# A change to a kernel

A Trainium2 kernel in raw Bass. Each change is traced through the code before it is run; then its result is given, and at the end why.

## The inputs

From the reference program:

~~~python
D_MODEL = 1024
BATCH = 1
SEQ = 256
DEPTH = 2
PLE_DIM = 256
EPS = 1e-6
N_ATTN_HEADS = 8
N_BUCKETS = 32
MAX_DISTANCE = 128
SC_WIDTH = D_MODEL // 2
CONV_WIDTH = 3
SWA_HEADS = N_ATTN_HEADS
SWA_KV_HEADS = 2
SWA_HEAD_DIM = (D_MODEL // 2) // SWA_HEADS
SWA_WINDOW = 128
SWA_BLOCK = 128
SWA_Q_WIDTH = SWA_HEADS * SWA_HEAD_DIM
SWA_KV_WIDTH = SWA_KV_HEADS * SWA_HEAD_DIM
D_IN_EVEN = 3 * SC_WIDTH + SWA_Q_WIDTH + 2 * SWA_KV_WIDTH
MOBA_HEADS = N_ATTN_HEADS
MOBA_HEAD_DIM = D_MODEL // MOBA_HEADS
MOBA_BLOCK = 256
MOBA_TOPK = 3
MOBA_Q_CHUNK = 32
D_FF = ((8 * D_MODEL // 3 + 127) // 128) * 128
N_EXPERTS = 8
TOP_K = 2
D_FF_EXPERT = 7 * D_MODEL // 2
N_EVEN = (DEPTH + 1) // 2
N_ODD = DEPTH // 2
kernel_name = "hybrid_conv_swa_moba_moe_trunk"
_drawn_inputs = setup_inputs
def setup_inputs(seed: int = 0) -> dict:
    key = jax.random.key(seed)
    ks = iter(jax.random.split(key, 40))
    f32 = jnp.float32
    def dense(shape, fan_in):
        return jax.random.normal(next(ks), shape, f32) * (fan_in ** -0.5)
    def gain(shape):
        return 1.0 + 0.05 * jax.random.normal(next(ks), shape, f32)
    return {
        "x": jax.random.normal(next(ks), (BATCH, SEQ, D_MODEL), f32),
        "p": jax.random.normal(next(ks), (DEPTH, BATCH, SEQ, PLE_DIM), f32),
        "rel_bias": 0.5 * jax.random.normal(next(ks), (N_BUCKETS, N_ATTN_HEADS), f32),
        "final_norm": gain((D_MODEL,)),
        "e_norm_mix": gain((N_EVEN, D_MODEL)),
        "e_w_in": dense((N_EVEN, D_MODEL, D_IN_EVEN), D_MODEL),
        "e_conv_w": dense((N_EVEN, CONV_WIDTH, SC_WIDTH), CONV_WIDTH),
        "e_sinks": 0.5 * jax.random.normal(next(ks), (N_EVEN, SWA_HEADS), f32),
        "e_w_out": dense((N_EVEN, SC_WIDTH + SWA_Q_WIDTH, D_MODEL), SC_WIDTH + SWA_Q_WIDTH),
        "e_norm_ffn": gain((N_EVEN, D_MODEL)),
        "e_ffn_gate": dense((N_EVEN, D_MODEL, D_FF), D_MODEL),
        "e_ffn_up": dense((N_EVEN, D_MODEL, D_FF), D_MODEL),
        "e_ffn_down": dense((N_EVEN, D_FF, D_MODEL), D_FF),
        "e_norm_ple": gain((N_EVEN, D_MODEL)),
        "e_ple_gate": dense((N_EVEN, D_MODEL, D_MODEL), D_MODEL),
        "e_ple_proj": dense((N_EVEN, PLE_DIM, D_MODEL), PLE_DIM),
        "o_norm_mix": gain((N_ODD, D_MODEL)),
        "o_w_qkv": dense((N_ODD, D_MODEL, 3 * D_MODEL), D_MODEL),
        "o_w_o": dense((N_ODD, D_MODEL, D_MODEL), D_MODEL),
        "o_norm_ffn": gain((N_ODD, D_MODEL)),
        "o_router": dense((N_ODD, D_MODEL, N_EXPERTS), D_MODEL),
        "o_exp_gate": dense((N_ODD, N_EXPERTS, D_MODEL, D_FF_EXPERT), D_MODEL),
        "o_exp_up": dense((N_ODD, N_EXPERTS, D_MODEL, D_FF_EXPERT), D_MODEL),
        "o_exp_down": dense((N_ODD, N_EXPERTS, D_FF_EXPERT, D_MODEL), D_FF_EXPERT),
        "o_norm_ple": gain((N_ODD, D_MODEL)),
        "o_ple_gate": dense((N_ODD, D_MODEL, D_MODEL), D_MODEL),
        "o_ple_proj": dense((N_ODD, PLE_DIM, D_MODEL), PLE_DIM),
    }
def setup_inputs(seed=0):
    import zlib
    import numpy as np
    out = dict(_drawn_inputs(seed))
    spreads = {}
    factors = {'e_sinks': 4.742, 'o_norm_ple': 66.872, 'e_norm_ple': 3.262, 'o_norm_mix': 2.96}
    for name, (base, spread) in spreads.items():
        noise = np.random.default_rng([zlib.crc32(name.encode()), seed]).standard_normal(out[name].shape)
        drawn = base * np.exp(spread * noise) if base else spread * noise
        out[name] = jnp.asarray(drawn.astype(out[name].dtype))
    for name, factor in factors.items():
        out[name] = (out[name] * factor).astype(out[name].dtype)
    return out
~~~

## The kernel

This version passes the check below. Parts that the changes do not touch are left out, as marked.

~~~python
from contextlib import ExitStack
import numpy as np
import concourse.bass as bass
from concourse import mybir
F32 = mybir.dt.float32
F32R = mybir.dt.float32r
I32 = mybir.dt.int32
U32 = mybir.dt.uint32
ALU = mybir.AluOpType
ACT = mybir.ActivationFunctionType
AX = mybir.AxisListType.X
P = 128
SEQ, D, HEADS, BUCKETS, PLE = 256, 1024, 8, 32, 256
TT = SEQ // P
KC = D // P
EPS = 1e-6
HALF = 512
# ... lines 18 to 24 left out
EXPERTS, TOP_K, D_FFE = 8, 2, 3584
BLOCKS = D_FFE // HALF
EXTRA = 3
JOBS = EXPERTS + EXTRA
TILE = 2048
RAW, SPLIT = 6, 3
Q0_T, KV_T, CONV_T = 0, 2, 3
OUT0_T = 9
FFN_T = 13
PLE0_T = FFN_T + 3 * PAIRS
QKV_T = PLE0_T + 5
OUT1_T = QKV_T + 3 * HEADS // 2
# ... lines 37 to 42 left out
C_BEFORE = 4 * P
C_EIDX = C_BEFORE + EXPERTS * EXPERTS
# ... lines 45 to 59 left out
    for layer, reach in ((0, SWA_WINDOW), (1, SEQ)):
# ... lines 61 to 65 left out
def trunk(nc, x, p, rel_bias, final_norm, e_norm_mix, e_w_in, e_conv_w, e_sinks, e_w_out,
# ... lines 67 to 74 left out
    with ExitStack() as ctx:
        def sb(name, shape, dt=F32):
            return ctx.enter_context(nc.sbuf_tensor(name, shape, dt))
        def sem(name):
            return ctx.enter_context(nc.semaphore(name))
# ... lines 80 to 83 left out
        xn = sb("xn", [P, TT, D])
        x_hi = sb("x_hi", [P, KC, SEQ], F32R)
        x_lo = sb("x_lo", [P, KC, SEQ], F32R)
# ... lines 87 to 94 left out
        gain = sb("gain", [P, D])
        gainT = sb("gainT", [P, KC, 6])
# ... lines 97 to 104 left out
        rstd = sb("rstd", [P, TT])
# ... lines 106 to 112 left out
        hg = work[:, 4 * D:6 * D].rearrange("p (t n) -> p t n", t=TT)
# ... lines 114 to 155 left out
        E = EXPERTS
        R = lambda a, n: route[:, a:a + n]
        logit = R(0, 16).rearrange("p (t e) -> p t e", t=TT)
        top, negtop = R(16, 2), R(24, 2)
# ... lines 160 to 171 left out
        tmp2 = R(888, 128).rearrange("p (t e f) -> p t e f", t=TT, e=E)
        before = cst[:, C_BEFORE:C_EIDX].rearrange("p (e f) -> p e f", e=E)
# ... lines 174 to 176 left out
        mine = R(704, 32).rearrange("p (k t e) -> p k t e", k=TOP_K, t=TT)
# ... lines 178 to 182 left out
        bank = [ctx.enter_context(nc.psum_tensor(f"bank{i}", [P, HALF], F32)) for i in range(8)]
        tile_loaded = [sem(f"tile_loaded{i}") for i in range(RAW)]
        hi_made, lo_made, tile_used = sem("hi_made"), sem("lo_made"), sem("tile_used")
        x_loaded, cst_loaded = [sem("x_loaded0"), sem("x_loaded1")], sem("cst_loaded")
        diag_in_loaded, aux_loaded = sem("diag_in_loaded"), sem("aux_loaded")
        gain_rows_loaded, gain_loaded = sem("gain_rows_loaded"), sem("gain_loaded")
        gainT_ready, gainT_made = sem("gainT_ready"), sem("gainT_made")
        rstd_made, rdiag_made = sem("rstd_made"), sem("rdiag_made")
        rrow_ready, rrow_made, rows_scaled = sem("rrow_ready"), sem("rrow_made"), sem("rows_scaled")
# ... lines 192 to 199 left out
        h_ready, squares_made, xn_ready = sem("h_ready"), sem("squares_made"), sem("xn_ready")
# ... lines 201 to 204 left out
        q1_made, k1_made, v1_made = sem("q1_made"), sem("k1_made"), sem("v1_made")
# ... lines 206 to 213 left out
        logits_ready, route_exp_ready, route_exp_made = sem("logits_ready"), sem("route_exp_ready"), sem("route_exp_made")
        chosen_ready, ranks_ready, jobs_ready = sem("chosen_ready"), sem("ranks_ready"), sem("jobs_ready")
        pick_made, gather_ready, xg_hi_made, xg_lo_made = sem("pick_made"), sem("gather_ready"), sem("xg_hi_made"), sem("xg_lo_made")
# ... lines 217 to 225 left out
        y_stored, y_rows_stored, y_gathered = sem("y_stored"), sem("y_rows_stored"), sem("y_gathered")
# ... lines 227 to 232 stand in the diff
            eng.wait_ge(count_ready, 1)
            return eng.value_load(job_int[0:1, EXTRA + 1:EXTRA + 2], min_val=EXPERTS - 1, max_val=JOBS - 1)
        def at(k, j=None, b=None):
# ... lines 236 to 253 left out
        QUARTERS = [(half, t) for half in range(2) for t in range(TT)]
        BANKS = [2 * t + half for half, t in QUARTERS]
# ... lines 256 to 259 left out
        def _(sp):
            def load(n, src, slot=None):
                if slot is not None or n >= RAW:
                    sp.wait_ge(lo_made, n - RAW + 1)
                slot = n % RAW if slot is None else slot
                sp.dma_start(raw[:, slot].rearrange("p (c n) -> p c n", c=src.shape[1]), src)\
                  .then_inc(tile_loaded[slot], 16)
            def cols_of(w, c0, n, k0=0, k=KC):
                return w[k0 * P:(k0 + k) * P, c0:c0 + n].rearrange("(c p) n -> p c n", p=P)
# ... lines 269 to 286 left out
            with sp.Fori(0, (PAIRS - 1) // 2) as r:
                for u in range(2):
                    i = 1 + u + 2 * r
                    for part, src in enumerate((gate_v[i], up_v[i], down_v[i - 1])):
                        n = FFN_T + 2 + 3 * u + part
                        load(n + 6 * r, src, slot=n % RAW)
            load(PLE0_T - 1, down_v[PAIRS - 1])
            load(PLE0_T, rows_of(e_ple_proj[0], 0))
# ... lines 295 to 301 stand in the diff
            eg = o_exp_gate[0].rearrange("e (c p) (b n) -> e b p c n", p=P, n=HALF)
            eu = o_exp_up[0].rearrange("e (c p) (b n) -> e b p c n", p=P, n=HALF)
            ed = o_exp_down[0].rearrange("e (i c p) n -> e i p c n", p=P, c=2)
            halves = tuple(enumerate(((eg, 0), (eg, 4), (eu, 0), (eu, 4))))
            def first(e, j, k):
# ... lines 307 to 345 left out
        def _(pool):
# ... lines 347 to 365 left out
            def link(ins):
                ins.then_inc(pool_step, 1)
                steps[0] += 1
                pool.wait_ge(pool_step, steps[0])
# ... lines 370 to 395 left out
            def find_rows():
# ... lines 397 to 405 left out
                for k in range(TOP_K):
                    pool.tensor_tensor(picked[:, k], mine[:, k], home, ALU.mult)
                    ins = pool.tensor_tensor(gated[:, k], mine[:, k], gate, ALU.mult)
                link(ins)
                for k in range(TOP_K):
                    sum_experts((gated[:, k], gate_of[:, k].unsqueeze(2)), (picked[:, k], rows[:, k].unsqueeze(2)))
                pool.tensor_scalar(row_of[:, :, :], rows, -1.0, None, ALU.add).then_inc(rows_made, 1)
            def route_rows():
                pool.wait_ge(xg_zeroed, 16)
# ... lines 415 to 420 stand in the diff
                        pool.indirect_dma_start(xg_dram, bass.IndirectOffsetOnAxis(ap=row_of[:, k, t:t + 1], axis=0),
                                                xn[:, t], None).then_inc(xg_scattered, 16)
# ... lines 423 to 425 left out
                with pool.Fori(0, last) as j:
                    pool.wait_ge(gather_ready, 2 * j + 2)
# ... lines 428 to 432 left out
                for k in range(TOP_K):
                    for t in range(TT):
# ... lines 435 to 445 stand in the diff
            load_gain(4)
            pool.wait_ge(x_lo_made, 2 * KC)
            pool.memset(zero_rows, 0.0).then_inc(zero_rows_made, 1)
# ... lines 449 to 462 stand in the diff
            act.dma_start(oh, onehots).then_inc(diag_in_loaded, 16)
            act.dma_start(rel[0:BUCKETS, :], rel_bias).then_inc(diag_in_loaded, 16)
            act.dma_start(rel[BUCKETS:BUCKETS + 1, :], consts[0:1, C_ONES:C_ONES + HEADS]).then_inc(diag_in_loaded, 16)
            act.dma_start(cst[:, :], consts).then_inc(cst_loaded, 16)
            def split(n, slot=None, rounds=None):
                slot = n % RAW if slot is None else slot
                rounds = n // RAW if rounds is None else rounds
                act.wait_ge(tile_loaded[slot], 16 * rounds + 16)
                act.activation(w_hi[:, slot % SPLIT], raw[:, slot], ACT.Copy).then_inc(hi_made, 1)
            def load_table(use, function):
                act.activation(table_probe[:, use:use + 1], cst[0:1, 0:1], function)
            def step(n, slot=None, rounds=None):
                act.wait_ge(tile_used, n + 1)
                split(n + SPLIT if slot is None else None, None if slot is None else (slot + SPLIT) % RAW, rounds)
            def square(i, q):
                half, t = QUARTERS[q] if i else (q % 2, q // 2)
                act.wait_ge(*((h_ready, 4 * (i - 1) + q + 1) if i else (x_loaded[t], 16)))
                at = slice(half * HALF, (half + 1) * HALF)
                act.activation(xn[:, t, at], h[:, t, at], ACT.Square, scale=(2 * D) ** -0.5,
                               accum_out=ssq[:, half, t:t + 1]).then_inc(squares_made, 1)
            def highs(i, half):
                for g in range(2 * half, 2 * half + 2):
                    act.wait_ge(xT_ready, 4 * i + g + 1)
                    for k in range(2 * g, 2 * g + 2):
# ... lines 487 to 509 stand in the diff
                    between()
            def row_of_rstd(use):
                act.wait_ge(rrow_ready, use)
                act.activation(rrow[:, :], bank[2 if use == 1 else 7][:, 0:SEQ], ACT.Copy).then_inc(rrow_made, 1)
            def attention(layer, lead, extra):
                first = layer * HEADS
                def exponentials(hd):
                    a = first + hd
                    s, st = score[:, a % 2], stat[:, a % 2]
                    act.wait_ge(negmax_ready, a + 1)
                    act.activation(s[:, 0:P], s[:, 0:P], ACT.Exp, bias=st[:, 1, 0:1], accum_out=st[:, 2, 0:1])
                    if layer == 0:
                        act.activation(st[:, 3, :], st[:, 1, :], ACT.Exp, bias=sink[:, hd:hd + 1])
                    act.activation(s[:, P:DIAGS], s[:, P:DIAGS], ACT.Exp, bias=st[:, 1, 1:2],
                                   accum_out=st[:, 2, 1:2]).then_inc(exp_made, 1)
                def output(hd):
                    act.wait_ge(oT_ready, first + hd + 1)
                    dst, src = head_out(layer, hd, m_hi)
                    act.activation(dst, src, ACT.Copy).then_inc(oT_hi_made, 1)
                if layer == 1:
                    lead()
                exponentials(0)
                exponentials(1)
                if layer == 0:
# ... lines 534 to 546 stand in the diff
                act.wait_ge(tile_loaded[n], 16)
                for dst, src in zip(by_group(w_hi[:, n], True), by_group(raw[:, n], False)):
                    ins = act.activation(dst, src, ACT.Copy)
                ins.then_inc(hi_made, 1)
# ... lines 551 to 560 left out
            act.activation(v0, bank[5][:, 0:SEQ].rearrange("p (t n) -> p t n", t=TT), ACT.Copy).then_inc(kv0_made, 1)
            split(KV_T + SPLIT)
            act.wait_ge(taps_ready, 1)
            act.activation(conv_w[:, :], bank[1][:, 0:12], ACT.Copy).then_inc(taps_made, 1)
            for l in range(2):
                act.wait_ge(pT_ready, l + 1)
                act.activation(p_hi[:, l], bank[6 + l][:, :].rearrange("p (c t) -> p c t", c=2), ACT.Copy).then_inc(p_hi_made, 1)
            act.activation(r_hi[:, :, :], r_raw[:, :, :], ACT.Copy).then_inc(r_hi_made, 1)
# ... lines 569 to 576 stand in the diff
                if part == 0:
                    if i:
                        act.wait_ge(conv_made, 1)
                    act.activation(c_sb, bank[(3 * i) % 4][:, :].rearrange("p (j t) -> p j t", j=2), ACT.Copy).then_inc(c_made, 1)
                if part == 2:
                    act.wait_ge(conv_made, i + 1)
                    act.activation(m_hi[:, 2 * i:2 * i + 2], conv_a, ACT.Copy).then_inc(conv_hi_made, 1)
# ... lines 584 to 600 left out
            with act.Fori(0, (PAIRS - 1) // 2) as r:
                for u in range(2):
                    n = FFN_T + 2 + 3 * u
                    ffn_up(n + 6 * r, 1 + u + 2 * r, 1 - u, n % RAW, (rounds(n) + r, rounds(n + 1) + r))
# ... lines 605 to 613 stand in the diff
                          zero_rows.unsqueeze(1).broadcast_to((P, EXTRA + 1, D))).then_inc(y_stored, 16)
            for i in range(3):
                step(PLE0_T + i)
# ... lines 617 to 621 left out
            def qkv_tile(i):
                act.wait_ge(tile_used, QKV_T + i + 1)
                if i == 2:
# ... lines 625 to 631 stand in the diff
                    for t in range(TT):
                        act.activation(v1[:, t, pair * 2 * P:(pair + 1) * 2 * P], bank[i % 4][:, t * SEQ:(t + 1) * SEQ], ACT.Copy,
                                       scale=rstd[:, t:t + 1]).then_inc(v1_made, 1)
# ... lines 635 to 644 left out
            step(OUT1_T + 2)
# ... lines 646 to 651 stand in the diff
                               bias=route[:, 24 + t:25 + t]).then_inc(route_exp_made, 1)
            load_table(3, ACT.Silu)
# ... lines 654 to 661 stand in the diff
            def st(k, j=None, b=None):
                n = MOE_T + k
                r = (n + SPLIT) // RAW
# ... lines 665 to 675 left out
            def block(b, j=None, y=False):
# ... lines 677 to 689 left out
                silu_of()
# ... lines 691 to 700 stand in the diff
# ... lines 701 to 725 left out
# ... lines 726 to 732 stand in the diff
                cols = slice(half * HALF, (half + 1) * HALF)
                act.activation(xn[:, t, cols], hg[:, t, cols], ACT.Copy, scale=rstd[:, t:t + 1]).then_inc(early_out, 1)
        PASSES = ((0, 1), (1, 0), (0, 0))
        @block.tensor
        def _(pe):
            def three(dst, stat_hl, mov_hl, start, stop, tick=None):
                for i, (a, b) in enumerate(PASSES):
                    mm = pe.matmul(dst, stat_hl[a], mov_hl[b], start=start and i == 0, stop=stop and i == 2)
                if tick is not None:
                    mm.then_inc(tick, 1)
            def w_tile(slot, n):
                return [w[:, slot % SPLIT].rearrange("p (c n) -> p c n", n=n) for w in (w_hi, w_lo)]
            def both(pair, *at):
                return [t[at] for t in pair]
            XHL, MHL = (x_hi, x_lo), (m_hi, m_lo)
            ALL = slice(None)
            def wait_tile(n):
                pe.wait_ge(lo_made, n + 1)
# ... lines 751 to 776 left out
            def token_tile(n, b, first, cols, tick):
                w = w_tile(n, 2 * P)
                for t in range(TT):
                    for k in range(KC):
# ... lines 781 to 790 stand in the diff
                    if norm is not None and pos == 0:
                        wait_chunks(norm, 1)
                    for kk in chunks:
                        three(bank[b0 + b][:, :], both(a, ALL, c0 + kk, slice(t * P, (t + 1) * P)),
                              both(w, ALL, kk, slice(half * HALF, (half + 1) * HALF)),
                              start and kk == 0, stop and kk == 1,
                              None if kk == 0 else tile_used if b == 3 else sum_ready if last else None)
            def turn_x(i, half):
                for g in range(2 * half, 2 * half + 2):
                    pe.wait_ge(*((h_ready, 4 * (i - 1) + 2 * half + 2) if i else (xn_ready, 2 * half + 2)))
                    for k in range(2 * g, 2 * g + 2):
                        for t in range(TT):
                            at = k % 2 * SEQ + t * P
                            mm = pe.transpose(bank[TURN_BANKS[i][g]][:, at:at + P], (h if i else xn)[:, t, k * P:(k + 1) * P], ident)
                    mm.then_inc(xT_ready, 1)
# ... lines 806 to 809 left out
            def attention(layer, qT_of, kT_of, v_of, lead, extra, out_tile):
                def scores(hd):
                    a = layer * HEADS + hd
                    b = bank[4 + a % 2]
                    if hd >= 2:
                        pe.wait_ge(negmax_ready, a - 1)
                    if layer == 1:
                        pe.wait_ge(q1_made, hd // 2 + 1)
                        pe.wait_ge(k1_made, hd // 2 + 1)
                    q, k = qT_of(hd), kT_of(hd)
                    pe.matmul(b[:, 0:P], q[:, 0:P], k[:, 0:P], start=True, stop=True)
                    pe.matmul(b[:, P:DIAGS], q[:, P:SEQ], k, start=True, stop=True).then_inc(scores_ready, 1)
                def output(hd):
                    a = layer * HEADS + hd
                    if layer == 1:
                        pe.wait_ge(v1_made, 2 * (hd // 2) + 2)
                    pe.wait_ge(probT_made, a + 1)
                    if hd:
                        pe.wait_ge(oT_lo_made, a)
                    o = head_out(layer, hd, m_hi)[1]
                    v, pT = v_of(hd), probT[:, hd % 2]
                    pe.matmul(o[:, 0:P], v[0], pT[:, 0:P], start=True, stop=True)
                    pe.matmul(o[:, P:SEQ], v[0], pT[:, P:2 * P], start=True, stop=False)
                    pe.matmul(o[:, P:SEQ], v[1], pT[:, 2 * P:DIAGS], start=False, stop=True).then_inc(oT_ready, 1)
# ... lines 834 to 836 left out
                scores(1)
                if layer == 0:
                    lead()
# ... lines 840 to 856 stand in the diff
                pe.matmul(bank[2 + l][0:HEADS, 0:DIAGS], rel[:, :], oh[:, l * DIAGS:(l + 1) * DIAGS],
# ... lines 858 to 879 left out
            w = w_tile(KV_T, 2 * P)
            for k in range(KC):
                three(bank[4][:, 0:SEQ], both(w, ALL, k, slice(0, P)), both(XHL, ALL, k), k == 0, k == KC - 1)
# ... lines 883 to 900 stand in the diff
# ... lines 901 to 941 left out
            with pe.Fori(0, (PAIRS - 1) // 2) as r:
                for u in range(2):
# ... lines 944 to 949 left out
# ... lines 950 to 969 stand in the diff
                            between=(lambda: row_of_rstd(2)) if i == 1 else None)
                else:
                    wait_tile(QKV_T + i)
                    token_tile(QKV_T + i, i % 4, 0, 2 * P, tile_used)
            def out_tile(i, chunks=(0, 1)):
                if i == 0:
                    pe.wait_ge(q1_made, 4)
                    pe.wait_ge(k1_made, 4)
                    pe.wait_ge(v1_made, 8)
                pe.wait_ge(oT_lo_made, HEADS + 2 * i + 1 + chunks[-1])
                down_tile(OUT1_T + i, MHL, 2 * i, 0, i == 0, i == 3, last=i == 3, chunks=chunks,
                          before={3: lambda: turn_x(4, 0)} if (i, chunks) == (3, (1,)) else None)
# ... lines 982 to 1019 left out
# ... lines 1020 to 1026 stand in the diff
                                       pick[:, t], start=t == 0, stop=t == TT - 1)
                    if c % 4 == 3:
                        mm.then_inc(gather_ready, 1)
# ... lines 1030 to 1112 left out
        def _(ve):
            steps = [0]
            def link(ins):
                ins.then_inc(vec_step, 1)
                steps[0] += 1
                ve.wait_ge(vec_step, steps[0])
            def split(n, slot=None):
                slot = n % RAW if slot is None else slot % RAW
                ve.wait_ge(hi_made, n + 1)
                ve.tensor_tensor(w_lo[:, slot % SPLIT], raw[:, slot], w_hi[:, slot % SPLIT], ALU.subtract).then_inc(lo_made, 1)
# ... lines 1123 to 1137 left out
            def rstd_diag():
                for t in range(TT):
                    ve.tensor_scalar(rdiag[:, t * P:(t + 1) * P], ident, rstd[:, t:t + 1], None, ALU.mult).then_inc(rdiag_made, 1)
            def lows(i, halves=(0, 1)):
                for k in [4 * half + c for half in halves for c in range(4)]:
                    ve.wait_ge(x_hi_made, KC * i + k // 2 * 2 + 2)
                    src = bank[TURN_BANKS[i][k // 2]][:, (k % 2) * SEQ:(k % 2 + 1) * SEQ]
                    ve.scalar_tensor_tensor(out=x_lo[:, k, :], in0=src, scalar=gainT[:, k, i:i + 1], in1=x_hi[:, k, :],
# ... lines 1146 to 1157 stand in the diff
                        ins = ve.scalar_tensor_tensor(out=at, in0=src, scalar=rstd[:, t:t + 1], in1=at, op0=ALU.mult, op1=ALU.add)
                    else:
                        ins = ve.tensor_tensor(at, at, src, ALU.add)
                    ins.then_inc(h_ready, 1)
            def attention(layer, scale, lead, extra):
                first = layer * HEADS
                def maxima(hd):
# ... lines 1165 to 1182 left out
                def output(hd):
                    ve.wait_ge(oT_hi_made, first + hd + 1)
                    dst, src = head_out(layer, hd, m_lo)
                    ve.tensor_tensor(dst, src, head_out(layer, hd, m_hi)[0], ALU.subtract).then_inc(oT_lo_made, 1)
# ... lines 1187 to 1192 left out
                for hd in range(HEADS):
# ... lines 1194 to 1196 left out
                    if layer == 0:
                        link(ve.tensor_tensor(st[:, 2], st[:, 2], st[:, 3], ALU.add))
                    link(ve.reciprocal(st[:, 4], st[:, 2]))
# ... lines 1200 to 1208 stand in the diff
            ve.memset(cu[:, :, 0:2], 0.0).then_inc(memsets_done, 1)
            for l in range(2):
                ve.wait_ge(diag_ready, l + 1)
                ve.tensor_copy(diag[:, l * DIAGS:(l + 1) * DIAGS], bank[2 + l][0:HEADS, 0:DIAGS]).then_inc(diag_copied, 1)
            for t in range(TT):
                ve.wait_ge(x_loaded[t], 16)
            def split_q(n):
                ve.wait_ge(hi_made, n + 1)
                for dst, src, hi in zip(by_group(w_lo[:, n], True), by_group(raw[:, n], False), by_group(w_hi[:, n], True)):
                    ins = ve.tensor_tensor(dst, src, hi, ALU.subtract)
# ... lines 1219 to 1232 left out
            for l in range(2):
                ve.wait_ge(p_hi_made, l + 1)
                ve.tensor_tensor(p_lo[:, l], bank[6 + l][:, :].rearrange("p (c t) -> p c t", c=2), p_hi[:, l],
                                 ALU.subtract).then_inc(p_lo_made, 1)
            ve.wait_ge(r_hi_made, 1)
            ve.tensor_tensor(r_lo[:, :, :], r_raw[:, :, :], r_hi[:, :, :], ALU.subtract).then_inc(r_lo_made, 1)
            ve.wait_ge(aux_loaded, 80)
            ve.wait_ge(taps_made, 1)
            ve.wait_ge(memsets_done, 2)
# ... lines 1242 to 1249 stand in the diff
                ps = bank[n % 4][:, :].rearrange("p (j t) -> p j t", j=2)
                if part == 1:
                    ve.wait_ge(c_made, i + 1)
                    link(ve.tensor_tensor(cu[:, 2 * i:2 * i + 2, 2:SEQ + 2], c_sb, ps, ALU.mult))
                    for tap in range(3):
                        for j in range(2):
                            src, w = cu[:, 2 * i + j, tap:tap + SEQ], conv_w[:, 4 * tap + 2 * i + j:4 * tap + 2 * i + j + 1]
                            if tap == 0:
                                ins = ve.tensor_scalar(conv_y[:, j], src, w, None, ALU.mult)
                            else:
                                ins = ve.scalar_tensor_tensor(out=conv_y[:, j], in0=src, scalar=w, in1=conv_y[:, j],
# ... lines 1261 to 1309 left out
            def embed(l, proj):
                for q, (half, t) in enumerate(QUARTERS):
                    b = 2 * t + half
                    ve.wait_ge(sig_made, 4 * l + q + 1)
                    ve.tensor_tensor(sig[:, b], sig[:, b], proj(b), ALU.mult).then_inc(gated_made, 1)
# ... lines 1315 to 1320 stand in the diff
            for i in range(3):
                split(PLE0_T + i + SPLIT)
# ... lines 1323 to 1327 left out
            link(ve.tensor_scalar(q_scale[:, :], rstd[:, :], MOBA_D ** -0.5, None, ALU.mult))
# ... lines 1329 to 1337 stand in the diff
                split(QKV_T + i + SPLIT)
            def beside1(hd):
                for i in qkv_beside(hd):
                    scale_k(i)
                if hd >= HEADS - 2:
                    split(OUT1_T + hd - HEADS + 2 + SPLIT)
# ... lines 1344 to 1363 stand in the diff
            ve.wait_ge(chosen_ready, 1)
            ve.wait_ge(route_exp_made, 2)
            link(ve.tensor_tensor(ex, ex, chosen, ALU.mult))
# ... lines 1367 to 1374 left out
            def share_routes():
# ... lines 1376 to 1380 left out
                for t in range(TT):
                    ve.tensor_scalar(jobs[:, 0:E, 0, t], pos1[:, t], -1.0, None, ALU.add)
                    ins = ve.tensor_scalar(gate[:, t], ex[:, t], rden[:, t:t + 1], None, ALU.mult)
                link(ins)
                for t in range(TT):
                    ve.tensor_copy(jobs[:, 0:E, 1, t], gate[:, t]).then_inc(ranked, 1)
            def gated_picks(j):
                ve.tensor_copy(job[:, :, :, :], jobs[:, bass.ds(j, 1), :, :]).then_inc(job_read, 1)
                ve.wait_ge(job_read, 1)
# ... lines 1390 to 1398 stand in the diff
            def scattered():
                for q, (half, t) in enumerate(QUARTERS):
                    ve.wait_ge(scatter_ready, q + 1)
                    at = h[:, t, half * HALF:(half + 1) * HALF]
                    ve.tensor_tensor(at, at, bank[4 + 2 * t + half][:, :], ALU.add).then_inc(h_ready, 1)
# ... lines 1404 to 1415 left out
            def hidT_of(count, hi=hidT_hi, low=hidT_lo):
                ve.wait_ge(hidT_hi_made, count)
                ve.tensor_tensor(low, bank[2][:, :].rearrange("p (c t) -> p c t", c=4), hi, ALU.subtract).then_inc(hidT_lo_made, 1)
            def block(b, j=None):
# ... lines 1420 to 1424 left out
                hidT_of(b if j is None else BLOCKS * j + b)
# ... lines 1426 to 1434 stand in the diff
                lo(k)
# ... lines 1436 to 1457 left out
            lows(5)
# ... lines 1459 to 1464 stand in the diff
        "e_norm_ffn", "e_ffn_gate", "e_ffn_up", "e_ffn_down", "e_norm_ple", "e_ple_gate", "e_ple_proj",
        "o_norm_mix", "o_w_qkv", "o_w_o", "o_norm_ffn", "o_router", "o_exp_gate", "o_exp_up", "o_exp_down",
# ... lines 1467 to 1479 left out
~~~

## The check

Each version is built for the chip and then run in the instruction-level simulator with its race detector on. The run must end, and the outputs must be finite and agree with the reference within bounds. A version can fail by a data race, a semaphore race, a deadlock, NaN or inf, wrong values, a read of memory that it has not written, or a refusal by the build. The simulator fills memory that was never written with NaN and refuses most reads of bytes that still belong to an earlier tile. The race detector takes semaphore waits and drains, with what follows from them, as order. Queue order serves between TensorE's matmuls and transposes, except in the row-tile case below; on another engine it does not order a compute instruction's write after an earlier compute instruction's read, whatever the distance. It also counts as data races, when nothing orders them, two engines on one PSUM bank and 32-partition quadrant, reads included; two matmuls from different row tiles of one tiling mode into one bank and quadrant; and two Pool instructions in which different Q7 cores both read or both write the same 16 partitions, the cores being counted from each operand's start partition. A wait on an engine's compute instruction covers its earlier compute instructions. Most reads of SBUF or PSUM bytes last written under another tensor's name are refused, padding included.

## Change 1, to the kernel above

~~~diff
--- before.py
+++ after.py
@@ -227,6 +227,8 @@
         out_stored = sem("out_stored")
         sum_ready = sem("sum_ready")
         h_weighted, early_out, late_out = sem("h_weighted"), sem("early_out"), sem("late_out")
+        tied = sem("tied")
+        rows_weighted = sem("rows_weighted")
         gates_made, proj_ready = sem("gates_made"), sem("proj_ready")
         block = ctx.enter_context(nc.Block())
         def last_job(eng):
@@ -295,7 +297,7 @@
             for i in range(4):
                 load(PLE0_T + 1 + i, rows_of(e_ple_gate[0], i))
             for i in range(3 * HEADS // 2):
-                load(QKV_T + i, cols_of(o_w_qkv[0], i % 3 * D + i // 3 * 2 * P, 2 * P))
+                load(QKV_T + i, cols_of(o_w_qkv[0], (1, 0, 2)[i % 3] * D + i // 3 * 2 * P, 2 * P))
             for i in range(4):
                 load(OUT1_T + i, rows_of(o_w_o[0], i))
             load(PROJ1_T, rows_of(o_ple_proj[0], 0))
@@ -415,6 +417,12 @@
                 pool.wait_ge(ranked, 1 + TT)
                 rank_experts()
                 find_rows()
+                pool.wait_ge(gain_loaded, 16)
+                pool.wait_ge(gather_ready, 2)
+                for t in range(TT):
+                    pool.tensor_tensor(xn[:, t], xn[:, t], gain[:, :], ALU.mult).then_inc(rows_weighted, 1)
+                pool.wait_ge(rows_weighted, TT)
+                load_gain(6)
                 pool.wait_ge(rows_made, 1)
                 for k in range(TOP_K):
                     for t in range(TT):
@@ -435,11 +443,6 @@
                         pool.indirect_dma_start(y_of[k][t], None, y_dram,
                                                 bass.IndirectOffsetOnAxis(ap=row_of[:, k, t:t + 1], axis=0))\
                             .then_inc(y_gathered, 16)
-                pool.wait_ge(gain_loaded, 32)
-                for q, (half, t) in enumerate(QUARTERS):
-                    cols = slice(half * HALF, (half + 1) * HALF)
-                    pool.wait_ge(h_ready, 4 * 5 + q + 1)
-                    pool.tensor_tensor(hg[:, t, cols], h[:, t, cols], gain[:, cols], ALU.mult).then_inc(h_weighted, 1)
             def load_gain(i):
                 pool.dma_start(gain[:, :], bass.AP(tensor=gains[i].tensor, offset=gains[i].offset, ap=[[0, P], [1, D]]))\
                     .then_inc(gain_loaded, 16)
@@ -449,14 +452,6 @@
             pool.wait_ge(zero_rows_made, 1)
             pool.dma_start(xg_dram.rearrange("(j p) d -> p j d", p=P),
                            zero_rows.unsqueeze(1).broadcast_to((P, JOBS, D))).then_inc(xg_zeroed, 16)
-            pool.wait_ge(gain_loaded, 16)
-            pool.wait_ge(rstd_made, 5)
-            for t in range(TT):
-                pool.tensor_scalar(xn[:, t], h[:, t], rstd[:, t:t + 1], None, ALU.mult).then_inc(rows_scaled, 1)
-                pool.wait_ge(rows_scaled, 2 * t + 1)
-                pool.tensor_tensor(xn[:, t], xn[:, t], gain[:, :], ALU.mult).then_inc(rows_scaled, 1)
-            pool.wait_ge(rows_scaled, 2 * TT)
-            load_gain(6)
             route_rows()
         @block.scalar
         def _(act):
@@ -487,23 +482,18 @@
                         act.activation(x_hi[:, k, :], bank[TURN_BANKS[i][g]][:, (k % 2) * SEQ:(k % 2 + 1) * SEQ], ACT.Copy,
                                        scale=gainT[:, k, i:i + 1]).then_inc(x_hi_made, 1)
             def norm(i, between):
-                if i in (0, 6):
+                if i == 0:
                     for q in range(4):
                         square(i, q)
-                    if i == 6:
-                        return
                     between()
                     act.wait_ge(gainT_made, 1)
                     highs(i, 0)
                     highs(i, 1)
                     return
                 for half in range(2):
-                    if i != 4:
-                        highs(i, half)
+                    highs(i, half)
                     square(i, 2 * half)
                     square(i, 2 * half + 1)
-                    if i == 4:
-                        highs(i, half)
                     if half == 0 and i != 4:
                         between()
                 if i == 4:
@@ -534,13 +524,15 @@
                     lead()
                 for hd in range(HEADS):
                     extra(hd)
+                    if layer == 1 and hd % 2 and hd + 1 < HEADS:
+                        exponentials(hd + 1)
                     if hd:
                         output(hd - 1)
                     act.wait_ge(probT_ready, first + hd + 1)
                     if hd == 0:
                         act.wait_ge(diag_stored, 16)
                     act.activation(probT[:, hd % 2], bank[6][:, 0:DIAGS], ACT.Copy).then_inc(probT_made, 1)
-                    if hd + 2 < HEADS:
+                    if hd + 2 < HEADS and (layer == 0 or hd % 2):
                         exponentials(hd + 2)
                 output(HEADS - 1)
             def split_q(n):
@@ -569,8 +561,8 @@
             def beside(hd):
                 if hd < 4:
                     conv_tile(hd + 2)
-                elif hd % 2:
-                    step(OUT0_T + hd // 2 - 2)
+                elif hd < 6:
+                    step(OUT0_T + hd - 4)
             def conv_tile(n):
                 act.wait_ge(tile_used, CONV_T + n + 1)
                 i, part = n // 3, n % 3
@@ -605,9 +597,11 @@
                     step(n + 2 + 6 * r, (n + 2) % RAW, rounds(n + 2) + r)
             def sigmoids(done, n):
                 act.wait_ge(rstd_made, 3 if done == 2 else 6)
-                for b in BANKS:
+                for q, b in enumerate(BANKS):
                     wait_sum(act, done, b, n)
                     act.activation(sig[:, b], bank[4 + b][:, :], ACT.Sigmoid, scale=rstd[:, b // 2:b // 2 + 1]).then_inc(sig_made, 1)
+                    if done == 4 and q:
+                        square(6, q - 1)
             norm(2, lambda: step(PLE0_T - 1))
             act.wait_ge(zero_rows_made, 1)
             act.dma_start(y_dram[(EXPERTS - 1) * P:, :].rearrange("(j p) d -> p j d", p=P),
@@ -625,7 +619,7 @@
                     act.wait_ge(xg_zeroed, 16)
                     act.wait_ge(y_stored, 16)
                 pair, part = i // 3, i % 3
-                if part == 0:
+                if part == 1:
                     act.activation(q1T[:, 2 * pair:2 * pair + 2], bank[i % 4][:, :].rearrange("p (j t) -> p j t", j=2),
                                    ACT.Copy).then_inc(q1_made, 1)
                 if part == 2:
@@ -646,6 +640,9 @@
             norm(4, lambda: step(OUT1_T + 3))
             act.wait_ge(logitT_ready, 1)
             act.activation(logitT, bank[4][0:EXPERTS, 0:SEQ], ACT.Copy).then_inc(logitT_made, 1)
+            act.wait_ge(rstd_made, 5)
+            for t in range(TT):
+                act.activation(xn[:, t], h[:, t], ACT.Copy, scale=rstd[:, t:t + 1]).then_inc(rows_scaled, 1)
             act.wait_ge(route_exp_ready, 1)
             for t in range(TT):
                 act.activation(route[:, 32 + 8 * t:40 + 8 * t], route[:, 8 * t:8 * t + 8], ACT.Exp,
@@ -654,8 +651,13 @@
             def projected(b):
                 act.wait_ge(*((tile_used, PROJ1_T + 1) if b == 3 else (proj_ready, b + 1)))
                 act.activation(proj1[:, b], bank[b][:, :], ACT.Copy).then_inc(proj_made, 1)
-            def gathered(j, halves=(0, 1)):
-                for half in halves:
+            def gathered_first(half):
+                act.wait_ge(gather_ready, half + 1)
+                for c in range(4):
+                    act.activation(x_hi[:, 4 * half + c, 0:P], bank[4 + half][:, c * P:(c + 1) * P], ACT.Copy,
+                                   scale=gainT[:, 4 * half + c, 4:5]).then_inc(xg_hi_made, 1)
+            def gathered(j):
+                for half in range(2):
                     act.wait_ge(gather_ready, 2 * j + (half + 1))
                     act.activation(x_hi[:, 4 * half:4 * half + 4, 0:P],
                                    bank[4 + half][:, :].rearrange("p (c t) -> p c t", c=4), ACT.Copy).then_inc(xg_hi_made, 1)
@@ -691,10 +693,10 @@
                 hidT_of(hid)
                 st(0, j, b)
                 st(1, j, b)
-            gathered(0, (0,))
+            gathered_first(0)
             projected(0)
             projected(1)
-            gathered(0, (1,))
+            gathered_first(1)
             step(PROJ1_T)
             projected(2)
             projected(3)
@@ -726,7 +728,7 @@
             norm(5, lambda: step(n - 1, (GATE1_T - 1) % RAW, (GATE1_T - 1 + SPLIT) // RAW + (JOB_TILES // RAW) * nj))
             step(n, GATE1_T % RAW, (GATE1_T + SPLIT) // RAW + (JOB_TILES // RAW) * nj)
             sigmoids(4, n + 3)
-            norm(6, None)
+            square(6, 3)
             act.wait_ge(h_weighted, 2)
             act.wait_ge(rstd_made, 7)
             for half, t in QUARTERS[:2]:
@@ -781,10 +783,10 @@
                         three(bank[b][:, t * cols:(t + 1) * cols], both(XHL, ALL, k, slice(t * P, (t + 1) * P)),
                               both(w, ALL, k, slice(first, first + cols)), k == 0, k == KC - 1,
                               tick if (t, k) == (TT - 1, KC - 1) else None)
-            def down_tile(n, a, c0, b0, start, stop, slot=None, last=False, norm=None, chunks=(0, 1), before=None):
+            def down_tile(n, a, c0, b0, start, stop, slot=None, last=False, norm=None, chunks=(0, 1), before=None, banks=BANKS):
                 wait_tile(n)
                 w = w_tile(n if slot is None else slot, D)
-                for pos, b in enumerate(BANKS):
+                for pos, b in enumerate(banks):
                     t, half = b // 2, b % 2
                     if before is not None and pos in before:
                         before[pos]()
@@ -840,17 +842,24 @@
                 for hd in range(HEADS):
                     a = layer * HEADS + hd
                     extra(hd)
+                    if layer == 1 and hd % 2 and hd + 1 < HEADS:
+                        scores(hd + 1)
                     if hd:
                         output(hd - 1)
                     pe.wait_ge(probs_ready, a + 1)
                     for c in range(3):
                         mm = pe.transpose(bank[6][:, c * P:(c + 1) * P], score[:, a % 2, c * P:(c + 1) * P], ident)
                     mm.then_inc(probT_ready, 1)
-                    if hd + 2 < HEADS:
+                    if hd + 2 < HEADS and (layer == 0 or hd % 2):
                         scores(hd + 2)
-                out_tile(2)
-                output(HEADS - 1)
-                out_tile(3, (0,))
+                if layer == 0:
+                    out_tile(3, (0,), BANKS[:2])
+                    output(HEADS - 1)
+                    out_tile(3, (0,), BANKS[2:])
+                else:
+                    out_tile(2)
+                    output(HEADS - 1)
+                    out_tile(3, (0,))
                 out_tile(3, (1,))
             pe.wait_ge(diag_in_loaded, 48)
             for l in range(2):
@@ -883,18 +892,20 @@
             token_tile(KV_T, 5, P, P, tile_used)
             def group(hd):
                 return slice(SWA_D * (hd // 4), SWA_D * (hd // 4) + SWA_D)
-            def out_tile(i, chunks=(0, 1)):
+            def out_tile(i, chunks=(0, 1), banks=BANKS):
                 if i == 0:
                     pe.wait_ge(conv_lo_made, 2)
                 if i >= 2:
                     pe.wait_ge(oT_lo_made, 4 * i - 6 + 2 * chunks[-1])
                 down_tile(OUT0_T + i, MHL, 2 * i, 0, i == 0, i == 3, last=i == 3, chunks=chunks,
-                          before={3: lambda: turn_x(1, 0)} if (i, chunks) == (3, (1,)) else None)
+                          before={3: lambda: turn_x(1, 0)} if (i, chunks) == (3, (1,)) else None, banks=banks)
             def beside(hd):
                 if hd < 4:
                     conv_tile(hd + 2)
+                elif hd < 6:
+                    out_tile(hd - 4)
                 else:
-                    out_tile(hd // 2 - 2, (hd % 2,))
+                    out_tile(2, (hd % 2,))
             def conv_tile(n):
                 if n == 1:
                     pe.wait_ge(taps_made, 1)
@@ -950,20 +961,33 @@
                     acc_down(n + 2 + 6 * r, HHL[u], n + 2, False)
             pe.wait_ge(hid_lo_made, PAIRS)
             acc_down(PLE0_T - 1, HHL[(PAIRS - 1) % 2], PLE0_T - 1, True)
+            def gate_by_bank(n, at):
+                for g in range(2):
+                    wait_tile(n + g)
+                for b in BANKS:
+                    t, half = b // 2, b % 2
+                    for g in range(2):
+                        w = w_tile(at + g, D)
+                        for kk in range(2):
+                            three(bank[4 + b][:, :], both(XHL, ALL, 4 + 2 * g + kk, slice(t * P, (t + 1) * P)),
+                                  both(w, ALL, kk, slice(half * HALF, (half + 1) * HALF)), False, (g, kk) == (1, 1),
+                                  None if kk == 0 else tile_used if b == 3 else sum_ready if g == 1 else None)
             def gate(i, n, at, before=None):
-                for g in range(4):
+                for g in range(4 if i == 2 else 2):
                     if i == 2 and g == 0:
                         wait_chunks(i, KC - 1)
                     down_tile(n + g, XHL, 2 * g, 4, g == 0, g == 3, at + g, last=g == 3, norm=i if g == 0 else None,
                               before=before if g == 0 else None)
                     if g == 0:
                         wait_chunks(i, KC - 1)
+                if i == 5:
+                    gate_by_bank(n + 2, at + 2)
             down_tile(PLE0_T, (p_hi[:, 0], p_lo[:, 0]), 0, 0, True, True, before={0: lambda: turn_x(2, 0), 2: lambda: turn_x(2, 1)})
             gate(2, PLE0_T + 1, PLE0_T + 1)
             turn_x(3, 0)
             def qkv_tile(i):
                 if i >= 4:
-                    made, each = ((q1_made, 1), (k1_made, 1), (v1_made, 2))[(i - 4) % 3]
+                    made, each = ((k1_made, 1), (q1_made, 1), (v1_made, 2))[(i - 4) % 3]
                     pe.wait_ge(made, each * ((i - 4) // 3 + 1))
                 if i % 3 < 2:
                     up_tile(QKV_T + i, i % 4, norm=None if i else 3,
@@ -1020,7 +1044,7 @@
             pe.matmul(bank[5][:, 16:24], ones, chosen[1], start=False, stop=True).then_inc(ranks_ready, 1)
             def gather_first():
                 pe.wait_ge(pick_made, TT)
-                pe.wait_ge(rows_scaled, 2 * TT)
+                pe.wait_ge(rows_scaled, TT)
                 for c in range(KC):
                     for t in range(TT):
                         mm = pe.matmul(bank[4 + c // 4][:, (c % 4) * P:(c % 4 + 1) * P], xn[:, t, c * P:(c + 1) * P],
@@ -1146,12 +1170,11 @@
                                             op0=ALU.mult, op1=ALU.subtract).then_inc(x_lo_made, 1)
             def last_norm():
                 rsqrt(6)
-                ve.wait_ge(h_weighted, 4)
                 for half, t in QUARTERS[2:]:
                     at = slice(half * HALF, (half + 1) * HALF)
                     ve.tensor_scalar(xn[:, t, at], hg[:, t, at], rstd[:, t:t + 1], None, ALU.mult).then_inc(late_out, 1)
-            def add_banks(first, done, n):
-                for half, t in QUARTERS:
+            def add_banks(first, done, n, quarters=QUARTERS):
+                for half, t in quarters:
                     wait_sum(ve, done, 2 * t + half, n)
                     at, src = h[:, t, half * HALF:(half + 1) * HALF], bank[first + 2 * t + half][:, :]
                     if done == 1:
@@ -1200,9 +1223,11 @@
                     ve.tensor_scalar(s[:, 0:P], s[:, 0:P], st[:, 4, 0:1], None, ALU.mult)
                     ve.tensor_scalar(s[:, P:DIAGS], s[:, P:DIAGS], st[:, 4, 1:2], None, ALU.mult).then_inc(probs_ready, 1)
                     extra(hd)
+                    if layer == 1 and hd % 2 and hd + 1 < HEADS:
+                        maxima(hd + 1)
                     if hd:
                         output(hd - 1)
-                    if hd + 2 < HEADS:
+                    if hd + 2 < HEADS and (layer == 0 or hd % 2):
                         maxima(hd + 2)
                 output(HEADS - 1)
             ve.memset(zeros_r[:, :].bitcast(F32), 0.0).then_inc(memsets_done, 1)
@@ -1242,8 +1267,8 @@
             def beside(hd):
                 if hd < 4:
                     conv_tile(hd + 2)
-                elif hd % 2:
-                    split(OUT0_T + hd // 2 - 2 + SPLIT)
+                elif hd < 6:
+                    split(OUT0_T + hd - 4 + SPLIT)
             def conv_tile(n):
                 i, part = n // 3, n % 3
                 ve.wait_ge(tile_used, CONV_T + n + 1)
@@ -1315,6 +1340,10 @@
                     ve.wait_ge(gated_made, 4 * l + q + 1)
                     at = h[:, t, half * HALF:(half + 1) * HALF]
                     ve.tensor_tensor(at, at, sig[:, b], ALU.add).then_inc(h_ready, 1)
+                    if l == 1:
+                        ve.wait_ge(h_ready, 4 * 5 + q + 1)
+                        cols = slice(half * HALF, (half + 1) * HALF)
+                        ve.tensor_tensor(hg[:, t, cols], at, gain[:, cols], ALU.mult).then_inc(h_weighted, 1)
             lows(2)
             split(PLE0_T - 1 + SPLIT)
             rsqrt(2)
@@ -1329,9 +1358,9 @@
             split(PLE0_T + 4 + SPLIT)
             def scale_k(i):
                 pair, part = i // 3, i % 3
-                if part == 1:
+                if part == 0:
                     ve.wait_ge(tile_used, QKV_T + i + 1)
-                    if i == 1:
+                    if i == 0:
                         ve.wait_ge(rrow_made, 2)
                     ve.tensor_tensor(k1T[:, 2 * pair:2 * pair + 2], bank[i % 4][:, :].rearrange("p (j t) -> p j t", j=2),
                                      rrow[:, :].unsqueeze(1).broadcast_to((P, 2, SEQ)), ALU.mult).then_inc(k1_made, 1)
@@ -1344,20 +1373,23 @@
             scale_k(0)
             scale_k(1)
             attention(1, q_scale, lambda: scale_k(2), beside1)
-            add_banks(0, 3, OUT1_T + 3)
-            lows(4)
+            add_banks(0, 3, OUT1_T + 3, QUARTERS[:3])
+            lows(4, (0,))
+            add_banks(0, 3, OUT1_T + 3, QUARTERS[3:])
+            lows(4, (1,))
             rsqrt(4)
             ve.wait_ge(logits_ready, 1)
             for t in range(TT):
                 ins = ve.tensor_scalar(logit[:, t], bank[5][:, t * E:(t + 1) * E], rstd[:, t:t + 1], None, ALU.mult)
             link(ins)
-            link(ve.tensor_reduce(top, logit, AX, ALU.max))
-            ve.tensor_scalar(negtop, top, -1.0, None, ALU.mult).then_inc(route_exp_ready, 1)
             mine = logit.unsqueeze(3).broadcast_to((P, TT, E, E))
             other = logit.unsqueeze(2).broadcast_to((P, TT, E, E))
             ve.tensor_tensor(tmp, other, mine, ALU.is_gt)
-            link(ve.tensor_tensor(tmp2, other, mine, ALU.is_equal))
-            link(ve.tensor_tensor(tmp2, tmp2, before.unsqueeze(1).broadcast_to((P, TT, E, E)), ALU.mult))
+            ve.tensor_tensor(tmp2, other, mine, ALU.is_equal)
+            link(ve.tensor_reduce(top, logit, AX, ALU.max))
+            ve.tensor_tensor(tmp2, tmp2, before.unsqueeze(1).broadcast_to((P, TT, E, E)), ALU.mult).then_inc(tied, 1)
+            ve.tensor_scalar(negtop, top, -1.0, None, ALU.mult).then_inc(route_exp_ready, 1)
+            ve.wait_ge(tied, 1)
             link(ve.tensor_tensor(tmp, tmp, tmp2, ALU.add))
             link(ve.tensor_reduce(rank, tmp, AX, ALU.add))
             ve.tensor_scalar(chosen, rank, TOP_K - 0.5, None, ALU.is_lt).then_inc(chosen_ready, 1)
@@ -1390,9 +1422,15 @@
                 for t in range(TT):
                     ve.tensor_scalar(pick_g[:, t], iota, job[:, 0, 0, t:t + 1], job[:, 0, 1, t:t + 1], ALU.is_equal, ALU.mult)\
                         .then_inc(pick_made, 1)
-            def gathered(j, halves=(0, 1)):
-                for half in halves:
-                    ve.wait_ge(xg_hi_made, 2 * j + (half + 1))
+            def gathered_first(half):
+                ve.wait_ge(xg_hi_made, 4 * half + 4)
+                for k in range(4 * half, 4 * half + 4):
+                    ins = ve.scalar_tensor_tensor(out=x_lo[:, k, 0:P], in0=bank[4 + half][:, k % 4 * P:(k % 4 + 1) * P],
+                                                  scalar=gainT[:, k, 4:5], in1=x_hi[:, k, 0:P], op0=ALU.mult, op1=ALU.subtract)
+                ins.then_inc(xg_lo_made, 1)
+            def gathered(j):
+                for half in range(2):
+                    ve.wait_ge(xg_hi_made, 2 * j + (KC - 2 + half + 1))
                     at = x_lo[:, 4 * half:4 * half + 4, 0:P]
                     ve.tensor_tensor(at, bank[4 + half][:, :].rearrange("p (c t) -> p c t", c=4),
                                      x_hi[:, 4 * half:4 * half + 4, 0:P], ALU.subtract).then_inc(xg_lo_made, 1)
@@ -1426,9 +1464,9 @@
                 lo(0, j, b)
                 hidden_of(b, j)
             split(OUT1_T + 2 + SPLIT)
-            gathered(0, (0,))
+            gathered_first(0)
             share_routes()
-            gathered(0, (1,))
+            gathered_first(1)
             split(OUT1_T + 3 + SPLIT)
             split(PROJ1_T + SPLIT)
             for k in range(3):
@@ -1459,6 +1497,7 @@
             split(GATE1_T + SPLIT - 1 + JOB_TILES * nj, GATE1_T + SPLIT - 1)
             split(GATE1_T + SPLIT + JOB_TILES * nj, GATE1_T + SPLIT)
             rsqrt(5)
+            ve.wait_ge(gain_loaded, 32)
             embed(1, lambda b: proj1[:, b])
             last_norm()
 _INS = ["x", "p", "rel_bias", "final_norm", "e_norm_mix", "e_w_in", "e_conv_w", "e_sinks", "e_w_out",
~~~

### Trace

1. The hunks, in order.
 - New semaphores `tied`, `rows_weighted`.
 - QKV loads go K, Q, V within each pair.
 - Pool: `xn *= gain` and `load_gain(6)` move after `gather_ready` 2; the final `hg` product and the old row scaling leave Pool.
 - ScalarE `norm`: i = 6 leaves, i = 4 puts highs before squares.
 - Attention layer 1 (ScalarE, PE, VectorE): heads regrouped in pairs.
 - `beside` in layer 0: whole out tiles at heads 4 and 5; tail split by `banks`.
 - `sigmoids(4)` interleaves `square(6, q-1)`.
 - ScalarE makes `rows_scaled` (2 increments).
 - `gathered_first` applies `gainT[:, k, 4]`; `xg_hi_made` counts 8 for the first job.
 - PE `gate_by_bank`.
 - VectorE: `hg` in `embed`, the `h_weighted` wait dropped from `last_norm`, adds and lows split, the tie product moved.

2. Rows of `xn`. ScalarE writes `xn[:, t]` from `h` after `rstd_made` 5. That wait covers the squares that also wrote `xn`, since the rstd depends on `squares_made`. PE waits `rows_scaled, TT` = 2, matching two increments. Pool then waits `gather_ready, 2`, which comes at c = 7, so PE has finished reading both banks' worth. The in-place product increments `rows_weighted`; Pool waits 2 before `load_gain(6)` and before the scatter. Write after read, `gain` reload and scatter read are all ordered.

3. Could Pool's new wait deadlock? PE's `gather_first` needs `pick_made` and `rows_scaled`. VectorE does `gathered_first(0)`, then `share_routes`, whose `ranked` feeds Pool. The printed first-gather waits are not on anything Pool does after `ranked`, so no cycle forms.

4. `gathered_first` counts. ScalarE increments 4 per half. VectorE waits 4 and 8, then reads the same bank, so the two engines are not in one bank together. For j = 1, `2*j + (KC-2+half+1)` gives 9 and 10; ScalarE's later gathers add one per half: 9, 10. `xg_lo_made` still gains one per half. The values agree in form: high = ps·gain, low = ps·gain − high, and later jobs read rows already multiplied by gain. Other waits on `xg_hi_made`, if any, are in lines left out.

5. QKV order. Part 0 is K: VectorE `scale_k(0)` reads bank 0 and waits `rrow_made` 2. PE makes that row inside tile 1. Can PE reach tile 1 while VectorE waits? Tiles through QKV_T+2 are already split, because `split(PLE0_T + 4 + SPLIT)` is PLE0_T+7 = QKV_T+2 and precedes it. Tile 1 uses bank 1, so nothing needs bank 0 empty. Even if ScalarE's row copy came after its tile 2, PE could finish tile 2. PE's bank reuse table now starts with `k1_made`: tile 4 (bank 0) waits k, tile 5 (bank 1) waits q, tile 6 (bank 2) waits v. Right.

6. Layer 1 pairing. PE scores go 0, 1 first; at hd = 1: 2 before `output(0)`, 3 after the transposes; hd = 3: 4, 5; hd = 5: 6, 7; hd = 7 none. ScalarE and VectorE follow the same order. Trip hd = 1: PE `extra(1)`, `scores(2)` waits `negmax_ready` 9, which head 0's maxima already gave. VectorE takes `maxima(2)` after `probs_ready` of head 1. ScalarE `exponentials(2)` follows, then `output(0)` on PE, whose `probT_made` came at hd = 0. Transposes of head 1 need only its probs. Then scores 3, maxima 3, exponentials 3. Head 0's score slot was transposed at hd = 0. No cycle; the slot waits inside `maxima` are left out, but the reuse is later than before, not earlier.

7. Layer 0 out tiles. `out_tile(0)` at hd = 4 waits `conv_lo_made` 2, after which conv's banks are read out. ScalarE `step(OUT0_T)` at hd = 4 waits OUT0_T+1, given at b = 3, kk = 1 of that same trip. hd = 5 likewise. Tile 2 waits `oT_lo_made` 2 then 4; at hd = 7 more than 4 are done. The tail: `out_tile(3, (0,), BANKS[:2])` waits 6, `output(7)` follows, then the banks 1, 3, then chunk 1 waits 8. Each bank gets chunk 0 once, and ticks come only with kk = 1. Accumulation and `tile_used` counts hold.

8. `gate_by_bank(n+2, at+2)`. It waits for tile n+3 before consuming n+2. Tile n+3's slot needs `tile_used` n+1, given by tile n. So no deadlock. Slots of n+2 and n+3 differ modulo 3. Chunks 4+2g+kk give 4..7. Only b = 3 ticks `tile_used`, twice, after all other banks; `sum_ready` ticks once per other bank. The first tile gave the start flag. Banks 4..7 match the sigmoid reads, and the Trainium skill's PSUM page treats separate banks as safe for concurrent engines.

9. Norm 4. VectorE adds three quarters, then `lows(4, (0,))`, which needs ScalarE `highs(4, 0)`, which needs `turn_x(4, 0)` at `h_ready` 14. Two adds give that. The fourth add follows, giving `h_ready` 16 for half 1. ScalarE's squares 0 and 1 in between wait 13 and 14. It runs through.

10. Final norm. `square(6, q-1)` waits `h_ready` 20+q, from the quarter whose sigmoid was already issued; no cycle. `ssq` was read by the rstd that `rstd_made` 6 announces. VectorE waits `gain_loaded` 32 before `hg`. Does dropping `h_weighted, 4` leave `hg` unordered on VectorE itself? The Trainium skill's VectorE page says queue order alone does not make such a read safe. The last square waits `h_ready` 24, issued before the last `hg` product, so it does not cover it. However `last_norm` also reads `rstd` that `rsqrt(6)` just wrote on VectorE, with no printed wait after it; the old `h_weighted` wait was on Pool and could not order that. So `rsqrt` must wait on its own later instruction, which covers the earlier `hg` product. Its body is left out. ScalarE's early half waits `h_weighted` 2.

11. Router ties. The `link` on `tensor_reduce(top)` covers the two comparisons before it; the product then reads `tmp2`, `negtop` reads `top`, and `tied` 1 precedes the sum. Closed.

12. Nothing found fails. The riskiest access is `last_norm` reading `hg` on VectorE, closed by the waiting inside `rsqrt(6)`; next is the in-place `xn` product, closed by `pool.wait_ge(gather_ready, 2)`. The forecast is a pass, with doubt left for the omitted lines.

Verdict before the run: it passes the check (chance of passing: 81 in 100).

### Result

The version passed the check. It also gave the right result on a Trainium2 chip.

## Why change 1 passed

A near version failed with a data race:

~~~text
PsumBankConflict: PSUM bank conflict (core 0): DVE READ(bank4) and the earlier Activation READ(bank4) both use PSUM bank 4, partitions 0-31, and nothing orders them: the earlier instruction is Activation instruction #276 and engine DVE is only synchronized with Activation instructions through #273.
Prior Instruction I-1324 : ACT Activation out=[dt.float32r@x_hi_set+768:[[2048, 128], [1, 128]]] in=[dt.float32@bank4_set+384:[[512, 128], [1, 128]], 0, dt.float32@gainT_set+22:[[48, 128], [1, 1]], 0] func=ActivationFunctionType.Copy  update:S[xg_hi_made]++1
[cut]
~~~

From that version to this one:

~~~diff
--- before.py
+++ after.py
@@ -1424,6 +1424,6 @@
                         .then_inc(pick_made, 1)
             def gathered_first(half):
+                ve.wait_ge(xg_hi_made, 4 * half + 4)
                 for k in range(4 * half, 4 * half + 4):
-                    ve.wait_ge(xg_hi_made, k + 1)
                     ins = ve.scalar_tensor_tensor(out=x_lo[:, k, 0:P], in0=bank[4 + half][:, k % 4 * P:(k % 4 + 1) * P],
                                                   scalar=gainT[:, k, 4:5], in1=x_hi[:, k, 0:P], op0=ALU.mult, op1=ALU.subtract)
~~~

The easiest place to break is `gathered_first`. ScalarE now reads one PSUM bank in four activations, each with `.then_inc(xg_hi_made, 1)`, and VectorE then reads the same bank to form `x_lo`. `ve.wait_ge(xg_hi_made, 4 * half + 4)` stands before VectorE's loop, giving 4 for bank 4 and 8 for bank 5, so ScalarE has finished all four reads of the bank before VectorE's first.

The near version waited `k + 1` inside the loop. At k = 0 that admits VectorE after one activation. The message shows this: VectorE is synchronized through Activation #273, yet bank 4 is also read by Activation #276. Its operands (`bank4_set+384`, `x_hi_set+768`, `gainT_set+22`) are chunk c = 3: 3·128, 3·256, 3·6+4. So #273 is likely c = 0 and the VectorE read k = 0.

The deciding rule is that two engines on one bank and quadrant conflict even when both read and use different columns. The check's text states it, reads included; the Trainium skill's PSUM page states it for different columns too, and measured wrong data and status 1004 on trn2. No chip run of the near version is shown. Later jobs keep their order: each half has one activation, and VectorE waits 9 and 10 for j = 1.

The trace in hindsight. Step 4 decided it: "VectorE waits 4 and 8, then reads the same bank, so the two engines are not in one bank together" is the protection the near version lacked. Step 10 inferred the wait inside `rsqrt`, whose body is left out; step 4 left other waits on `xg_hi_made` open, and step 6 the waits inside `maxima`. The pass means none of these failed in the simulator, and the run on the chip gave the right result.

To carry over. When one PSUM evacuation is split into several instructions and a second engine reads the same bank, check that its wait covers the last of those reads in the bank and quadrant, not just the chunk it needs.
